# Two-layer trunk: three attention kinds, then a sixteen-expert gated MLP

A Trainium2 kernel in raw Bass, and a series of changes to it. Each change is traced through the code, then its result is given.

Each of two layers normalises the rows, projects them with `in_units`, runs three kinds of attention heads, projects back with `out_units`, and then sends tokens through sixteen experts in rounds of up to 64 slots per expert. SP streams weight units of 2048 columns into `ring`: four slots in `raw`, and during the expert phase four more in `spare`. The scalar engine's `cut` copies each half unit into `wh`, the vector engine's `cut` puts the remainder into `wl`, and the tensor engine multiplies both parts; `wh` and `wl` hold four halves. `lo_ready` tells SP and the tensor engine which halves are split, and `cut_free` tells the scalar engine which halves are used up. GpSimd gathers token rows for each expert and scatters `expert_out`, ordered by `xt_banked`, `out_ready` and `out_free`.

## The inputs

The reference program's inputs, by name, type and shape:

~~~text
x: float32 [1, 256, 2048]
attn_norm: float32 [2, 2048]
w_in: float32 [2, 2048, 6149]
b_forget: float32 [2, 5]
qnorm_diff: float32 [2, 64]
knorm_diff: float32 [2, 64]
lam_q1: float32 [2, 64]
lam_k1: float32 [2, 64]
lam_q2: float32 [2, 64]
lam_k2: float32 [2, 64]
subln_diff: float32 [2, 128]
onorm_sb: float32 [2, 128]
qnorm_fox: float32 [2, 128]
knorm_fox: float32 [2, 128]
onorm_fox: float32 [2, 128]
w_out: float32 [2, 2048, 2048]
ffn_norm: float32 [2, 2048]
w_router: float32 [2048, 16]
router_bias: float32 [16]
w_gate: float32 [2, 16, 2048, 512]
w_up: float32 [2, 16, 2048, 512]
w_down: float32 [2, 16, 512, 2048]
~~~

## The kernel

This version passes the check below. Parts that the changes do not touch are left out, as marked.

~~~python
from contextlib import ExitStack, contextmanager
import numpy as np
import concourse.bass as bass
from concourse import mybir
F32 = mybir.dt.float32
F32R = mybir.dt.float32r
I32 = mybir.dt.int32
U32 = mybir.dt.uint32
ALU = mybir.AluOpType
ACT = mybir.ActivationFunctionType
AX = mybir.AxisListType.X
P = 128
D, SEQ, DEPTH = 2048, 256, 2
NT = SEQ // P
NC = D // P
HD = 128
NH = D // HD
HB = HC = NH // 3
HA = NH - HB - HC
WIN = 3 * D
FPAD = HC + 1
NE, NG, F = 16, 4, D // 4
EG = NE // NG
EPS = 1e-6
SLOTS = P // 2
STACK = 2 * SLOTS
BIG = 1e30
NOWHERE = 1048576.0
COLS = 512
UNIT = 4 * COLS
HALF = UNIT // 2
PART = 2 * D * F // (P * UNIT)
IN_UNITS = WIN * D // (P * UNIT)
OUT_UNITS = D * D // (P * UNIT)
EXP_UNITS = 3 * D * F // (P * UNIT)
NBLOCKS = (IN_UNITS + OUT_UNITS) // 4
RAW = 4
DEEP = 8
CUT = 4
QA, KA, VA = 0, HA * HD, 2 * HA * HD
QB, KB, VB = 3 * HA * HD, (3 * HA + HB) * HD, (3 * HA + 2 * HB) * HD
QC = 3 * (HA + HB) * HD
KC, VC = QC + HC * HD, QC + 2 * HC * HD
HEADS = [(g, i) for i in range(HA) for g in "abc" if i < {"a": HA, "b": HB, "c": HC}[g]]
QKV = {"a": (QA, KA, VA), "b": (QB, KB, VB), "c": (QC, KC, VC)}
MIX = {"a": 0, "b": HA, "c": HA + HB}
HALVES_A = 4 * HA
NORMS = HALVES_A + 2 * HC
SPAN = P + SEQ
ROWS = (slice(0, P), slice(P, SPAN))
SM = {}
# ... lines 52 to 56 left out
SMALL = _at
CN = {}
# ... lines 59 to 64 left out
CONST = _at
XT = {False: {PART + 4: 0, 2 * PART + 1: 1}, True: {2: 0, PART + 2: 1}}
XT_MOVE = {f: {h + CUT + 1: g for h, g in at.items()} for f, at in XT.items()}
GATE_OUT = PART + CUT - 1
GATE_TURN = PART + 1
UP_OUT = CUT - 1
UP_TURN = 1
STORE = {2 * PART + CUT - 1: 0, 2 * PART + CUT: 1, 2 * PART + CUT + 1: 2, 2 * PART + CUT + 2: 3}
def shape_constants():
    t = np.zeros((P, CONST), np.float32)
    i, j = np.arange(P)[:, None], np.arange(P)[None, :]
    def put(name, v):
        t[:, CN[name][0]:CN[name][1]] = v
# ... lines 78 to 90 left out
    put("gcode", np.tile(NG - np.arange(NG), NT)[None, :])
    put("ecode", np.tile(NE - np.arange(NE), NT)[None, :])
    return t
FIXED = {
# ... lines 95 to 112 left out
class Tally:
    def __init__(self, e, sems, start=None, counted=()):
        self.e, self.sems = e, sems
        self.start = start or {}
# ... lines 117 to 123 left out
    def due(self, k, n=1):
        e = self.e
        self.n[k] = self.n.get(k, 0) + n
        if k in self.reg:
            if k not in self.base:
                self.base[k] = e.snap(self.reg[k])
            value = self.base[k] + self.n[k]
        else:
            a, b = FIXED[k]
            value = self.start.get(k, 0) + self.n[k] + self.layer * a
            if b:
                if "rounds" not in self.base:
                    self.base["rounds"] = e.snap(self.rounds)
                value = value + self.base["rounds"] * b
        return value
    def fence(self):
        self.e.sem_inc(self.sems["fence"], 1)
    def by(self, k, n):
        return self.due(k, n - self.n.get(k, 0))
    def ahead(self, k, n):
        value = self.due(k, n)
        self.n[k] -= n
        return value
    def settle(self):
        for k, r in self.reg.items():
            if self.n.get(k):
                self.e.reg_add(r, r, self.n[k])
                self.n[k] = 0
        self.base.clear()
    @contextmanager
    def loop(self, cm):
        self.fence()
        self.settle()
        fixed = {k: n for k, n in self.n.items() if k not in self.reg}
        with cm as i:
            self.base.clear()
            yield i
            self.settle()
            now = {k: n for k, n in self.n.items() if k not in self.reg}
            assert all(n == fixed.get(k, 0) for k, n in now.items()), (fixed, now)
    @contextmanager
    def layers(self):
        with self.loop(self.e.Fori(0, DEPTH)) as layer:
            self.layer = layer
            yield layer
            self.layer = 0
            for k, n in self.n.items():
                if k not in self.reg:
                    assert n <= FIXED[k][0], (k, n)
                    self.n[k] = 0
    @contextmanager
    def one_round(self):
        e = self.e
        go = e.alloc_register("go")
        self.fence()
        e.reg_mov(go, 1)
        self.settle()
        with self.loop(e.While(lambda: e.snap(go))):
            before = dict(self.n)
            yield
            e.wait_ge(self.sems["again_ready"], self.due("again_ready"))
            self.fence()
            e.reg_mov(go, e.value_load(self.again, min_val=0, max_val=1))
            if self.tells:
                e.sem_inc(self.sems["again_read"], 1)
            for k in self.n:
                if k not in self.reg:
                    assert self.n[k] - before.get(k, 0) in (0, FIXED[k][1]), (k, self.n[k])
                    self.n[k] = before.get(k, 0)
            e.reg_add(self.rounds, self.rounds, 1)
def trunk(nc, x_in, in_units, forget_w, out_units, expert_units, norms, small_in, const_in, router_in,
          rows_dram, picks_dram, out):
    with ExitStack() as ctx:
        def sb(name, shape, dt=F32):
            return ctx.enter_context(nc.sbuf_tensor(name, shape, dt))
        def sem(name):
            return ctx.enter_context(nc.semaphore(name))
        bank = [ctx.enter_context(nc.psum_tensor(f"bank{i}", [P, COLS], F32)) for i in range(8)]
# ... lines 202 to 208 left out
        wh = sb("wh", [P, CUT, HALF], F32R)
        wl = sb("wl", [P, CUT, HALF], F32R)
        const = sb("const", [P, CONST])
        small = sb("small", [P, SMALL])
        qkT = sb("qkT", [P, 2, 2, SEQ])
        wT = sb("wT", [P, 2, SPAN])
        actT = sb("actT", [P, F // P, STACK], F32R)
        fc = sb("fc", [P, NC, 2 * FPAD], F32R)
        fcr = sb("fcr", [P, NC, FPAD])
        rt = sb("rt", [P, NC, 2 * NE], F32R)
        stat = sb("stat", [P, 3, NT, NORMS])
        soft = sb("soft", [P, 3, 4, 4])
        logf = sb("logf", [P, 3, NT, HC])
# ... lines 222 to 228 left out
        turned_qk = qkT[:, :, :, :].rearrange("p a b n -> p (a b n)")
        def table(at, width, form=None, **sizes):
            ap = turned_qk[:, at:at + width]
            return ap.rearrange(form, **sizes) if form else ap
# ... lines 233 to 240 left out
        def cst(name):
            return const[:, CN[name][0]:CN[name][1]]
        def sml(name):
            return small[:, SM[name][0]:SM[name][1]]
# ... lines 245 to 249 left out
        router_raw = rows[:, 0, 0:NC * NE].rearrange("p (c n) -> p c n", c=NC)
        spare = proj[:, :, :].rearrange("p t n -> p (t n)")
        ring = [raw[:, j, :] for j in range(RAW)] + [spare[:, j * UNIT:(j + 1) * UNIT] for j in range(DEEP - RAW)]
        gathered = [spare[0:SLOTS, (4 + b) * D:(5 + b) * D] for b in range(2)]
        picked = [spare[:, k * D:(k + 1) * D] for k in range(2 * NT)]
        expert_out = [rows[0:SLOTS, b, :] for b in range(2)]
        lower = wide[0:SLOTS, :]
        stacked = [xh[:, b * (NC // 2):(b + 1) * (NC // 2), :].rearrange("p c (k n) -> p (c k) n", n=STACK)
                   for b in range(2)]
        turned_w = wT[:, :, :].rearrange("p a n -> p (a n)")
        wide_act = turned_w[:, 0:F]
        gate_act = turned_w[:, F:F + 4 * SLOTS]
        act = turned_qk[:, 592:592 + 4 * SLOTS]
        S = {n: sem(n) for n in (
            "start_landed x_landed out_stored router_ready hi_ready lo_ready cut_free block_out "
            "xt_banked xt_hi xt_lo gate_out gate_turned up_out up_turned sig_exp act_ready act_hi act_lo lower_ready "
            "sq_ready out_ready out_free proj_free "
            "act_done dve_done fence").split() + [k for k in FIXED if k not in ("cut_free", "block_out")]}
        for i in range(DEEP):
            S[f"raw_landed{i}"] = sem(f"raw_landed{i}")
        for i in range(2):
            S[f"gather_landed{i}"] = sem(f"gather_landed{i}")
            S[f"scattered{i}"] = sem(f"scattered{i}")
        def tally(e, start=None, counted=(), tells=True):
            t = Tally(e, S, start, counted)
            t.again, t.tells = again[0:1, 0:1], tells
            return t
        block = ctx.enter_context(nc.Block())
        @block.sync
        def _(e):
            e.dma_start(const[:, :], const_in).then_inc(S["start_landed"], 16)
            e.dma_start(router_raw, router_in).then_inc(S["start_landed"], 16)
            for t in range(NT):
                e.dma_start(x[:, t, :], x_in[t * P:(t + 1) * P, :]).then_inc(S["x_landed"], 16)
            t_ = tally(e, counted=("lo_ready", "proj_free"))
            def load(units, at, slots=RAW, behind=RAW):
                for j in range(slots):
                    e.wait_ge(S["lo_ready"], t_.due("lo_ready", 2) + 2 * (DEEP - (behind if j < RAW else slots)))
                    e.dma_start(ring[j], units[bass.ds(at + j, 1)].rearrange("o p n -> (o p) n"))\
                        .then_inc(S[f"raw_landed{j}"], 16)
            with t_.layers() as layer:
                with t_.loop(e.Fori(0, IN_UNITS // RAW)) as i:
                    load(in_units, layer * IN_UNITS + i * RAW)
                with t_.loop(e.Fori(0, OUT_UNITS // RAW)) as i:
                    load(out_units, layer * OUT_UNITS + i * RAW)
                e.wait_ge(S["proj_free"], t_.due("proj_free"))
                t_.fence()
                with t_.one_round():
                    load(expert_units, layer * (NE * EXP_UNITS), DEEP)
                    with t_.loop(e.Fori(1, NE * EXP_UNITS // DEEP)) as i:
                        load(expert_units, layer * (NE * EXP_UNITS) + i * DEEP, DEEP, DEEP)
            e.wait_ge(S["x_ready"], NT * (2 * DEPTH + 1))
            for t in range(NT):
                e.dma_start(out[t * P:(t + 1) * P, :], x[:, t, :]).then_inc(S["out_stored"], 16)
            e.wait_ge(S["out_stored"], 16 * NT)
        @block.gpsimd
        def _(e):
            t_ = tally(e, start={"out_ready": 1},
                       counted=("xt_banked", "out_ready", "scattered0", "scattered1"))
            with t_.layers() as layer:
                e.dma_start(small[:, :], small_in[bass.ds(layer, 1)].rearrange("o p n -> (o p) n"))\
                    .then_inc(S["small_landed"], 16)
                e.dma_start(fcr[:, :, :], forget_w[bass.ds(layer, 1)].rearrange("o p c n -> (o p) c n"))\
                    .then_inc(S["small_landed"], 16)
                for k in range(2):
                    if k == 1:
                        e.wait_ge(S["gain_free"], t_.due("gain_free"))
                        t_.fence()
                    e.dma_start(wide[:, :], norms[bass.ds(layer * 2 + k, 1)].to_broadcast([P, D]))\
                        .then_inc(S["gain_landed"], 16)
                    e.wait_ge(S["rows_ready"], t_.due("rows_ready", NT))
                    t_.fence()
                for t in range(NT):
                    e.dma_start(rows_dram[t * P:(t + 1) * P, :], rows[:, t, :]).then_inc(S["rows_stored"], 16)
                e.wait_ge(S["rows_stored"], t_.due("rows_stored", 16 * NT))
                t_.fence()
                def gather(k):
                    e.indirect_dma_start(gathered[k % 2], None, rows_dram[:, :],
                                         bass.IndirectOffsetOnAxis(ap=tok_at[0:SLOTS, k % NE, :], axis=0),
                                         bounds_check=SEQ - 1, oob_is_err=False)\
                        .then_inc(S[f"gather_landed{k % 2}"], 16)
                def scatter(k):
                    e.wait_ge(S["out_ready"], t_.due("out_ready"))
                    t_.fence()
                    e.indirect_dma_start(picks_dram[:, :],
                                         bass.IndirectOffsetOnAxis(ap=put_at[0:SLOTS, k, :], axis=0),
                                         expert_out[k % 2], None,
                                         bounds_check=2 * SEQ - 1, oob_is_err=False)\
                        .then_inc(S[f"scattered{k % 2}"], 16)
                def freed(k):
                    e.wait_ge(S[f"scattered{k % 2}"], t_.due(f"scattered{k % 2}", 16))
                    t_.fence()
                    e.sem_inc(S["out_free"], 1)
                with t_.one_round():
                    e.wait_ge(S["tables_ready"], t_.due("tables_ready"))
                    t_.fence()
                    gather(0)
                    gather(1)
                    for k in range(NE + 2):
                        if k < NE:
                            e.wait_ge(S["xt_banked"], t_.due("xt_banked", 2))
                            t_.fence()
                        if k + 2 < NE:
                            gather(k + 2)
                        if k >= 3:
                            freed(k - 3)
                        if k >= 2:
                            scatter(k - 2)
                    freed(NE - 1)
                for k in range(2 * NT):
                    e.dma_start(picked[k], picks_dram[k * P:(k + 1) * P, :])\
                        .then_inc(S[f"picks_landed{k // NT}"], 16)
        @block.scalar
        def _(e):
            act_ = nc.scalar.activation
            t_ = tally(e, start={"block_out": 2, "out_ready": 0}, counted=(
                "cut_free", "block_out", *(f"raw_landed{j}" for j in range(DEEP)),
                "xt_banked", "gate_turned", "act_ready", "out_ready", "act_done"))
            def cut(h, slots=RAW, first=0):
                j = (first + h // 2) % slots
                if h % 2 == 0:
                    e.wait_ge(S[f"raw_landed{j}"], t_.due(f"raw_landed{j}", 16))
                e.wait_ge(S["cut_free"], t_.due("cut_free"))
                act_(wh[:, h % CUT, :], ring[j][:, h % 2 * HALF:(h % 2 + 1) * HALF], ACT.Copy)\
                    .then_inc(S["hi_ready"], 1)
            def root(n):
                e.wait_ge(S["log_ready"], t_.due("log_ready"))
                act_(stat[:, 1, :, 0:n], stat[:, 0, :, 0:n], ACT.Ln).then_inc(S["act_done"], 1)
                e.wait_ge(S["act_done"], t_.due("act_done"))
                act_(stat[:, 1, :, 0:n], stat[:, 1, :, 0:n], ACT.Exp, scale=-0.5).then_inc(S["root_ready"], 1)
            def norm_rows():
# ... lines 381 to 383 left out
                for g in range(NC // 2):
                    e.wait_ge(S["t_banked"], t_.due("t_banked"))
                    act_(xh[:, 2 * g:2 * g + 2, :], bank[4 + g % 4][:, :].rearrange("p (c n) -> p c n", c=2),
                         ACT.Copy).then_inc(S["t_hi"], 1)
            e.wait_ge(S["start_landed"], 32)
            act_(rt[:, :, 0:NE], router_raw, ACT.Copy).then_inc(S["router_ready"], 1)
            e.wait_ge(S["router_ready"], 2)
            e.wait_ge(S["x_landed"], 16 * NT)
            with t_.layers():
                e.wait_ge(S["x_ready"], t_.due("x_ready", NT))
                norm_rows()
                e.wait_ge(S["small_landed"], t_.due("small_landed", 32))
                act_(fc[:, :, 0:FPAD], fcr[:, :, :], ACT.Copy).then_inc(S["f_hi"], 1)
                e.wait_ge(S["lam_dots"], t_.due("lam_dots"))
                act_(lam[:, 0:2], lam[:, 0:2], ACT.Exp).then_inc(S["lam_exp"], 1)
                def block_cut(behind=None):
                    for h in range(2 * RAW):
                        cut(h)
                        if h == 5 and behind is not None:
                            squares(*behind)
                def squares(j, b):
                    e.wait_ge(S["block_out"], t_.due("block_out"))
                    t_.fence()
                    for t in range(NT):
                        last = act_(rows[:, t, b * COLS:(b + 1) * COLS], proj[:, t, bass.ds(j * COLS, COLS)],
                                    ACT.Square)
                    last.then_inc(S["sq_ready"], 1)
# ... lines 411 to 417 left out
                e.wait_ge(S["f_ready"], t_.due("f_ready"))
                act_(logf[:, 1, :, :], logf[:, 1, :, :], ACT.Exp).then_inc(S["act_done"], 1)
                e.wait_ge(S["act_done"], t_.due("act_done"))
                act_(logf[:, 1, :, :], logf[:, 1, :, :], ACT.Ln, bias=1.0).then_inc(S["f_log"], 1)
                e.wait_ge(S["d_banked"], t_.due("d_banked"))
                act_(dcum[:, :, :], bank[6][:, 0:NT * HC].rearrange("p (t h) -> p t h", t=NT), ACT.Copy)\
                    .then_inc(S["d_ready"], 1)
                e.wait_ge(S["d_turned"], t_.due("d_turned"))
                act_(ndcT[:, :], bank[6][0:HC, 0:SEQ], ACT.Copy, scale=-1.0).then_inc(S["dT_ready"], 1)
                def query(i):
                    g, _ = HEADS[i]
                    e.wait_ge(S["q_banked"], t_.by("q_banked", i + 1))
                    scale = {"a": sml("gqa"), "b": float(HD) ** -0.5, "c": sml("gqc")}[g]
                    act_(qkT[:, i % 2, 0, :], bank[4][:, 0:SEQ], ACT.Copy, scale=scale)\
                        .then_inc(S["qT_ready"], 1)
                def scores(i):
                    g, _ = HEADS[i]
                    b = i % 2
                    if g == "b":
                        e.wait_ge(S["s_banked"], t_.by("s_banked", i + 1))
                        if i >= 2:
                            e.wait_ge(S["m_banked"], t_.by("m_banked", i - 1))
                        act_(score[:, b, 0, :], bank[2 * b][:, 0:SPAN], ACT.Copy).then_inc(S["z_ready"], 1)
                        act_(score[:, b, 1, :], bank[2 * b][:, 0:SPAN], ACT.Abs).then_inc(S["act_done"], 1)
                        e.wait_ge(S["act_done"], t_.due("act_done"))
                        act_(score[:, b, 1, :], score[:, b, 1, :], ACT.Exp, scale=-1.0)\
                            .then_inc(S["act_done"], 1)
                        e.wait_ge(S["act_done"], t_.due("act_done"))
                        act_(score[:, b, 1, :], score[:, b, 1, :], ACT.Ln, bias=1.0)\
                            .then_inc(S["soft_ready"], 1)
# ... lines 448 to 456 left out
                def turned(i):
# ... lines 458 to 463 left out
                    e.wait_ge(S["m_banked"], t_.by("m_banked", i + 1))
                    act_(wT[:, b, :], bank[6][:, 0:SPAN], ACT.Copy).then_inc(S["wT_ready"], 1)
                def output(i):
                    g, h = HEADS[i]
# ... lines 468 to 497 left out
                with t_.loop(e.Fori(0, OUT_UNITS // RAW)):
                    for h in range(2 * RAW):
                        cut(h)
                e.wait_ge(S["block_out"], t_.due("block_out", OUT_UNITS // RAW))
                e.wait_ge(S["x_ready"], t_.due("x_ready", NT))
                norm_rows()
                e.wait_ge(S["r_summed"], t_.due("r_summed"))
                act_(route[:, 0, :, :], route[:, 0, :, :], ACT.Exp, scale=-1.0).then_inc(S["r_exp"], 1)
                def rows_hi(b, g):
                    e.wait_ge(S["xt_banked"], t_.due("xt_banked"))
                    act_(stacked[b][:, 8 * g:8 * g + 8, 0:SLOTS],
                         bank[7][:, :].rearrange("p (c n) -> p c n", n=SLOTS), ACT.Copy).then_inc(S["xt_hi"], 1)
                def gate_out():
                    act_(wide_act, bank[0][:, :], ACT.Copy).then_inc(S["gate_out"], 1)
                def gate_exp():
                    e.wait_ge(S["gate_turned"], t_.due("gate_turned"))
                    act_(gate_act, bank[6][:, 0:4 * SLOTS], ACT.Exp, scale=-1.0).then_inc(S["sig_exp"], 1)
                def up_out(k):
                    act_(wide_act, bank[1][:, :], ACT.Copy,
                         scale=slots[:, bass.ds(k, 1), 2:3].rearrange("p a b -> p (a b)"))\
                        .then_inc(S["up_out"], 1)
                def act_hi():
                    e.wait_ge(S["act_ready"], t_.due("act_ready"))
                    act_(actT[:, :, 0:SLOTS], act.rearrange("p (c n) -> p c n", n=SLOTS), ACT.Copy)\
                        .then_inc(S["act_hi"], 1)
                def store(k):
                    if k == 0:
                        e.wait_ge(S["out_ready"], t_.due("out_ready"))
                    act_(lower[:, k * COLS:(k + 1) * COLS], bank[2 + k][SLOTS:STACK, :], ACT.Copy)\
                        .then_inc(S["lower_ready"], 1)
                def step(b, k, first=False, last=False):
                    at = 0 if first or b == 1 else 4
                    for h in range((2 if first else 3) * PART):
                        cut(h, DEEP, at)
                        if h == UP_OUT and not first:
                            up_out(k - 1)
                        if h == UP_OUT + 2 and not first:
                            act_hi()
                        if h == GATE_OUT:
                            gate_out()
                        if h == GATE_OUT + 2:
                            gate_exp()
                        if h in XT_MOVE[first] and not last:
                            rows_hi(1 - b, XT_MOVE[first][h])
                        if h in STORE and not first:
                            store(STORE[h])
                with t_.one_round():
                    for g in range(2):
                        rows_hi(0, g)
                    step(0, 0, first=True)
                    with t_.loop(e.Fori(0, NE // 2 - 1)) as i:
                        step(1, i * 2 + 1)
                        step(0, i * 2 + 2)
                    step(1, NE - 1, last=True)
                    for h in range(PART):
                        cut(h, DEEP, 4)
                        if h == UP_OUT:
                            up_out(NE - 1)
                            act_hi()
                    e.wait_ge(S["cut_free"], t_.ahead("cut_free", CUT))
                    for k in range(4):
                        store(k)
        @block.tensor
        def _(e):
            mm = nc.tensor.matmul
            t_ = tally(e, start={"lo_ready": 2 * DEEP},
                       counted=("lo_ready", "block_out", "xt_lo", "gate_out", "up_out", "act_lo", "out_ready",
                                "gather_landed0", "gather_landed1"))
            def three(out, at, tok, rh, rl, start, stop):
                mm(out, xh[:, at, tok], rh, start=start, stop=False)
                mm(out, xh[:, at, tok], rl, start=False, stop=False)
                return mm(out, xl[:, at, tok], rh, start=False, stop=stop)
# ... lines 570 to 597 left out
            def blocks():
                for b in range(2):
                    e.wait_ge(S["block_out"], t_.due("block_out"))
                    for h in range(2 * RAW):
                        e.wait_ge(S["lo_ready"], t_.due("lo_ready"))
                        for c in range(2):
                            k = slice(c * COLS, (c + 1) * COLS)
# ... lines 605 to 609 left out
            def turn(i):
                g, h = HEADS[i]
                for k, done in enumerate(("q_banked", "k_banked")):
                    at = QKV[g][k] + h * HD
                    for t in range(NT):
                        last = e.transpose(bank[4 + k][:, t * P:(t + 1) * P], proj[:, t, at:at + HD], ident)
                    last.then_inc(S[done], 1)
# ... lines 617 to 669 left out
                              proj[:, u, at:at + HD], start=(u == 0), stop=(u == 1))
                last.then_inc(S["o_banked"], 1)
            def turn_gathered(b, g):
                if g == 0:
                    e.wait_ge(S[f"gather_landed{b}"], t_.due(f"gather_landed{b}", 16))
                e.wait_ge(S["xt_lo"], t_.due("xt_lo"))
                t_.fence()
                for c in range(8):
                    at = (8 * g + c) * P
                    last = e.transpose(bank[7][:, c * SLOTS:(c + 1) * SLOTS], gathered[b][:, at:at + P],
                                       ident[0:SLOTS, 0:SLOTS])
                last.then_inc(S["xt_banked"], 1)
            def turn_act(at, out, turned):
                e.wait_ge(S[out], t_.due(out))
                for k in range(F // P):
                    last = mm(bank[6][:, at + k * SLOTS:at + (k + 1) * SLOTS], wide_act[:, k * P:(k + 1) * P],
                              cst("fold"), start=True, stop=True)
                last.then_inc(S[turned], 1)
            def up_half(b, m, h):
                e.wait_ge(S["lo_ready"], t_.due("lo_ready"))
                for c in range(2):
                    k = slice(c * COLS, (c + 1) * COLS)
# ... lines 692 to 696 left out
            def down_half(h):
                if h == 0:
                    e.wait_ge(S["out_ready"], t_.due("out_ready"))
                    e.wait_ge(S["act_lo"], t_.due("act_lo"))
                e.wait_ge(S["lo_ready"], t_.due("lo_ready"))
                k = h // 2
                for c in range(2):
                    r = slice(c * COLS, (c + 1) * COLS)
                    o = bank[2 + 2 * (h % 2) + c][:, :]
                    mm(o, actT[:, k, :], wh[:, h % CUT, r], start=(k == 0), stop=False)
                    last = mm(o, actT[:, k, :], wl[:, h % CUT, r], start=False, stop=(k == 3))
                last.then_inc(S["cut_free"], 1)
            def step(b, first=False, last=False):
                for h in range((2 if first else 3) * PART):
                    if h < PART:
                        up_half(b, 0, h)
                    elif h < 2 * PART and not first:
                        down_half(h - PART)
                    else:
                        up_half(b, 1, h % PART)
                    if h == UP_TURN and not first:
                        turn_act(4 * SLOTS, "up_out", "up_turned")
                    if h == GATE_TURN:
                        turn_act(0, "gate_out", "gate_turned")
                    if h in XT[first] and not last:
                        turn_gathered(1 - b, XT[first][h])
                if not last:
                    e.wait_ge(S["xt_lo"], t_.ahead("xt_lo", 1))
            e.sem_inc(S["cut_free"], CUT)
            e.wait_ge(S["start_landed"], 32)
            e.wait_ge(S["router_ready"], 2)
            with t_.layers():
# ... lines 729 to 772 left out
                with t_.one_round():
# ... lines 774 to 780 left out
                    for g in range(2):
                        turn_gathered(0, g)
                    e.wait_ge(S["xt_lo"], t_.ahead("xt_lo", 1))
                    step(0, first=True)
                    with t_.loop(e.Fori(0, NE // 2 - 1)):
# ... lines 786 to 792 left out
        def _(e):
            v = nc.vector
            t_ = tally(e, start={"cut_free": CUT, "block_out": 2}, tells=False,
                       counted=("hi_ready", "sq_ready", "xt_hi", "sig_exp", "act_hi", "up_turned", "lower_ready",
                                "out_free", "dve_done"))
            def cut(h, slots=RAW, first=0):
                e.wait_ge(S["hi_ready"], t_.due("hi_ready"))
                v.tensor_tensor(wl[:, h % CUT, :],
                                ring[(first + h // 2) % slots][:, h % 2 * HALF:(h % 2 + 1) * HALF],
                                wh[:, h % CUT, :].bitcast(F32), ALU.subtract).then_inc(S["lo_ready"], 1)
            def blocks(n, empty, summed=None):
                def one(behind):
                    for h in range(2 * RAW):
                        cut(h)
                        if h == 3 and behind is not None:
                            empty(*behind)
                        if h == 7 and behind is not None and summed:
                            summed(*behind)
# ... lines 811 to 814 left out
                one((n - 2, 0))
                e.wait_ge(S["cut_free"], t_.due("cut_free", 2 * RAW * n))
                empty(n - 1, 1)
                if summed:
                    summed(n - 1, 1)
                e.wait_ge(S["block_out"], t_.due("block_out", n))
            def refine(n, scale):
                for k, (a, b) in scale.items():
# ... lines 823 to 853 left out
            def scaled_heads(ap, r, n):
                view = ap.rearrange("p (h n) -> p h n", h=n)
                width = view.shape[2]
                return v.tensor_tensor(view, view, r.unsqueeze(2).to_broadcast([P, n, width]), ALU.mult)
            e.wait_ge(S["start_landed"], 32)
            e.wait_ge(S["router_ready"], 1)
            v.tensor_tensor(rt[:, :, NE:2 * NE], router_raw, rt[:, :, 0:NE].bitcast(F32), ALU.subtract)\
                .then_inc(S["router_ready"], 1)
            e.wait_ge(S["router_ready"], 2)
            e.wait_ge(S["x_landed"], 16 * NT)
            e.sem_inc(S["lo_ready"], 2 * DEEP)
            e.sem_inc(S["block_out"], 2)
            e.sem_inc(S["x_ready"], NT)
            e.sem_inc(S["again_read"], 4)
            e.sem_inc(S["out_ready"], 1)
            e.sem_inc(S["xt_lo"], 1)
            e.sem_inc(S["out_free"], 2)
            with t_.layers():
# ... lines 872 to 881 left out
                for k in range(2):
# ... lines 883 to 885 left out
                    if k == 0:
                        ins.then_inc(S["dve_done"], 1)
                        e.wait_ge(S["dve_done"], t_.due("dve_done"))
                ins.then_inc(S["lam_dots"], 1)
                e.wait_ge(S["lam_exp"], t_.due("lam_exp"))
                v.tensor_tensor(lam[:, 2:3], lam[:, 0:1], lam[:, 1:2], ALU.subtract).then_inc(S["dve_done"], 1)
# ... lines 892 to 894 left out
                def to_proj(j, b):
                    for t in range(NT):
                        last = v.tensor_scalar(proj[:, t, bass.ds(j * COLS, COLS)], bank[2 * b + t][:, :],
                                               1.0, None, ALU.mult)
                    last.then_inc(S["block_out"], 1)
                def sum_squares(j, b):
                    e.wait_ge(S["sq_ready"], t_.due("sq_ready"))
# ... lines 902 to 915 left out
                for t in range(NT):
                    scaled_heads(proj[:, t, 0:HALVES_A * 64], stat[:, 2, t, 0:HALVES_A], HALVES_A)
                    ins = scaled_heads(proj[:, t, QC:QC + 2 * HC * HD], stat[:, 2, t, HALVES_A:NORMS], 2 * HC)
                ins.then_inc(S["head_norms"], 1)
                e.wait_ge(S["f_banked"], t_.due("f_banked"))
                for t in range(NT):
                    ins = v.tensor_tensor(logf[:, 0, t, :], bank[4 + t][:, 0:HC], sml("bf"), ALU.add)
                ins.then_inc(S["dve_done"], 1)
                e.wait_ge(S["dve_done"], t_.due("dve_done"))
                for t in range(NT):
                    ins = v.tensor_tensor(logf[:, 0, t, :], bank[4 + t][:, FPAD:FPAD + HC], logf[:, 0, t, :],
                                          ALU.add)
                ins.then_inc(S["dve_done"], 1)
                e.wait_ge(S["dve_done"], t_.due("dve_done"))
                v.scalar_tensor_tensor(out=logf[:, 1, :, :], in0=logf[:, 0, :, :], scalar=-1.0,
# ... lines 931 to 936 left out
                def key(i):
                    g, _ = HEADS[i]
                    e.wait_ge(S["k_banked"], t_.by("k_banked", i + 1))
                    gain = {"a": sml("gka"), "b": 1.0, "c": sml("gkc")}[g]
                    v.tensor_scalar(qkT[:, i % 2, 1, :], bank[5][:, 0:SEQ], gain, None, ALU.mult)\
                        .then_inc(S["kT_ready"], 1)
                def scores(i):
# ... lines 944 to 967 left out
                    else:
# ... lines 969 to 972 left out
                        ins = v.scalar_tensor_tensor(out=s[:, 2 * P:SPAN], in0=lg[:, 2 * P:SPAN],
                                                     scalar=dcum[:, 1, h:h + 1], in1=cst("causal"),
                                                     op0=ALU.add, op1=ALU.add)
                    ins.then_inc(S["dve_done"], 1)
                    e.wait_ge(S["dve_done"], t_.due("dve_done"))
                    for t, r in enumerate(ROWS):
# ... lines 979 to 1044 left out
                def to_x(j, b):
                    for t in range(NT):
                        c = bass.ds(j * COLS, COLS)
                        last = v.tensor_tensor(x[:, t, c], bank[2 * b + t][:, :], x[:, t, c], ALU.add)
                    last.then_inc(S["block_out"], 1)
                blocks(OUT_UNITS // 4, to_x)
                e.sem_inc(S["x_ready"], NT)
                norm_rows()
                R = lambda k: route[:, k, :, :]
                G = lambda k: route[:, k, :, :].rearrange("p t (g n) -> p (t g) n", n=EG)
                def over(ap, n):
                    return ap.unsqueeze(2).to_broadcast([P, ap.shape[1], n])
                e.wait_ge(S["r_banked"], t_.due("r_banked"))
                for t in range(NT):
                    ins = v.tensor_copy(route[:, 0, t, :], bank[t][:, NE:2 * NE])
                ins.then_inc(S["dve_done"], 1)
                e.wait_ge(S["dve_done"], t_.due("dve_done"))
                for t in range(NT):
                    ins = v.tensor_tensor(route[:, 0, t, :], bank[t][:, 0:NE], route[:, 0, t, :], ALU.add)
                ins.then_inc(S["r_summed"], 1)
                e.wait_ge(S["r_exp"], t_.due("r_exp"))
                v.tensor_scalar(R(0), R(0), 1.0, None, ALU.add).then_inc(S["dve_done"], 1)
# ... lines 1067 to 1134 left out
                def rows_lo(b, g):
                    e.wait_ge(S["xt_hi"], t_.due("xt_hi"))
                    k = slice(8 * g, 8 * g + 8)
                    v.tensor_tensor(stacked[b][:, k, SLOTS:STACK], bank[7][:, :].rearrange("p (c n) -> p c n", n=SLOTS),
                                    stacked[b][:, k, 0:SLOTS].bitcast(F32), ALU.subtract).then_inc(S["xt_lo"], 1)
                def gate_plus():
                    e.wait_ge(S["sig_exp"], t_.due("sig_exp"))
                    v.tensor_scalar(gate_act, gate_act, 1.0, None, ALU.add).then_inc(S["dve_done"], 1)
                def gate_inverse():
                    e.wait_ge(S["dve_done"], t_.due("dve_done"))
                    v.reciprocal(gate_act, gate_act).then_inc(S["dve_done"], 1)
                def gate_silu():
                    e.wait_ge(S["dve_done"], t_.due("dve_done"))
                    v.tensor_tensor(gate_act, bank[6][:, 0:4 * SLOTS], gate_act, ALU.mult).then_inc(S["dve_done"], 1)
                def gated():
                    e.wait_ge(S["dve_done"], t_.due("dve_done"))
                    e.wait_ge(S["up_turned"], t_.due("up_turned"))
                    v.tensor_tensor(act, gate_act, bank[6][:, 4 * SLOTS:8 * SLOTS], ALU.mult)\
                        .then_inc(S["act_ready"], 1)
                def act_lo():
                    e.wait_ge(S["act_hi"], t_.due("act_hi"))
                    v.tensor_tensor(actT[:, :, SLOTS:STACK], act.rearrange("p (c n) -> p c n", n=SLOTS),
                                    actT[:, :, 0:SLOTS].bitcast(F32), ALU.subtract).then_inc(S["act_lo"], 1)
                def store(b, k):
                    if k == 0:
                        e.wait_ge(S["out_free"], t_.due("out_free"))
                    c = slice(k * COLS, (k + 1) * COLS)
                    e.wait_ge(S["lower_ready"], t_.due("lower_ready"))
                    ins = v.tensor_tensor(expert_out[b][:, c], bank[2 + k][0:SLOTS, :], lower[:, c], ALU.add)
                    if k == 3:
                        ins.then_inc(S["out_ready"], 1)
                def step(b, first=False, last=False):
                    at = 0 if first or b == 1 else 4
                    for h in range((2 if first else 3) * PART):
                        cut(h, DEEP, at)
                        if h == UP_OUT + 1 and not first:
                            gated()
                        if h == UP_OUT + 3 and not first:
                            act_lo()
                        if h == GATE_OUT + 3:
                            gate_plus()
                        if h == GATE_OUT + 4:
                            gate_inverse()
                        if h == GATE_OUT + 4 if first else h == GATE_OUT + 5:
                            gate_silu()
                        if h in XT_MOVE[first] and not last:
                            rows_lo(1 - b, XT_MOVE[first][h])
                        if h - 1 in STORE and not first:
                            store(1 - b, STORE[h - 1])
                with t_.one_round():
                    e.wait_ge(S["again_read"], t_.due("again_read", 4))
                    v.tensor_scalar(left[:, :], left[:, :], -float(SLOTS), None, ALU.add).then_inc(S["dve_done"], 1)
                    e.wait_ge(S["dve_done"], t_.due("dve_done"))
                    v.tensor_reduce(more[0:1, 0:1], left[0:1, :], AX, ALU.max).then_inc(S["dve_done"], 1)
                    e.wait_ge(S["dve_done"], t_.due("dve_done"))
# ... lines 1190 to 1213 left out
                    with t_.loop(e.Fori(0, NE // 2 - 1)):
                        step(1)
                        step(0)
                    step(1, last=True)
                    for h in range(PART):
                        cut(h, DEEP, 4)
                        if h == UP_OUT:
                            gated()
                            act_lo()
                    for k in range(4):
                        store(1, k)
                for k in range(2):
                    e.wait_ge(S[f"picks_landed{k}"], t_.due(f"picks_landed{k}", 16 * NT))
                    for t in range(NT):
                        ins = v.tensor_tensor(x[:, t, :], x[:, t, :], picked[k * NT + t], ALU.add)
                    ins.then_inc(S["dve_done"], 1)
                    e.wait_ge(S["dve_done"], t_.due("dve_done"))
                e.sem_inc(S["x_ready"], NT)
_INS = ("x", "in_units", "forget_w", "out_units", "expert_units", "norms", "small", "const", "router")
def kernel(x, attn_norm, w_in, b_forget, qnorm_diff, knorm_diff, lam_q1, lam_k1, lam_q2, lam_k2,
# ... lines 1234 to 1240 left out
    def by_columns(w):
        lead, n = w.shape[:-2], w.shape[-1] // COLS
        w = w.reshape(-1, D // (4 * P), 4, P, n, COLS)
        return np.ascontiguousarray(w.transpose(0, 4, 1, 3, 2, 5)).reshape(*lead, n * (D // (4 * P)), P, UNIT)
# ... lines 1245 to 1252 left out
    def put(name, a):
        small[:, :, SM[name][0]:SM[name][1]] = a
    for name, a, times in (("gqa", qnorm_diff, 2), ("gka", knorm_diff, 2), ("gqc", qnorm_fox, 1),
                           ("gkc", knorm_fox, 1), ("goa", subln_diff, 1), ("gob", onorm_sb, 1),
                           ("goc", onorm_fox, 1)):
        put(name, np.tile(np.asarray(a), (1, times))[:, :, None])
# ... lines 1259 to 1272 left out
    args = [nc.dram_tensor(k, a.shape, mybir.dt.from_np(a.dtype), kind="ExternalInput").ap()
            for k, a in arrays.items()]
    rows_dram = nc.dram_tensor("expert_rows", (SEQ, D), F32, kind="Internal").ap()
    picks_dram = nc.dram_tensor("picks", (2 * SEQ, D), F32, kind="Internal").ap()
    out = nc.dram_tensor("out_rows", (SEQ, D), F32, kind="ExternalOutput").ap()
# ... lines 1278 to 1281 left out
~~~

## The check

Each version is built for the chip and then run in the instruction-level simulator with its race detector on. The run must end, and the outputs must be finite and agree with the reference within bounds. A version can fail by a data race (a PSUM bank conflict among them), a semaphore race, a deadlock, NaN or inf, wrong values, a read of memory that it has not written, or a refusal by the build. The simulator fills memory that was never written with NaN and refuses most reads of bytes that still belong to an earlier tile.

## Change 1, to the kernel above

~~~diff
--- before.py
+++ after.py
@@ -282,9 +282,9 @@
             for t in range(NT):
                 e.dma_start(x[:, t, :], x_in[t * P:(t + 1) * P, :]).then_inc(S["x_landed"], 16)
             t_ = tally(e, counted=("lo_ready", "proj_free"))
-            def load(units, at, slots=RAW, behind=RAW):
+            def load(units, at, slots=RAW):
                 for j in range(slots):
-                    e.wait_ge(S["lo_ready"], t_.due("lo_ready", 2) + 2 * (DEEP - (behind if j < RAW else slots)))
+                    e.wait_ge(S["lo_ready"], t_.due("lo_ready", 2) + 2 * (DEEP - slots))
                     e.dma_start(ring[j], units[bass.ds(at + j, 1)].rearrange("o p n -> (o p) n"))\
                         .then_inc(S[f"raw_landed{j}"], 16)
             with t_.layers() as layer:
@@ -295,9 +295,8 @@
                 e.wait_ge(S["proj_free"], t_.due("proj_free"))
                 t_.fence()
                 with t_.one_round():
-                    load(expert_units, layer * (NE * EXP_UNITS), DEEP)
-                    with t_.loop(e.Fori(1, NE * EXP_UNITS // DEEP)) as i:
-                        load(expert_units, layer * (NE * EXP_UNITS) + i * DEEP, DEEP, DEEP)
+                    with t_.loop(e.Fori(0, NE * EXP_UNITS // DEEP)) as i:
+                        load(expert_units, layer * (NE * EXP_UNITS) + i * DEEP, DEEP)
             e.wait_ge(S["x_ready"], NT * (2 * DEPTH + 1))
             for t in range(NT):
                 e.dma_start(out[t * P:(t + 1) * P, :], x[:, t, :]).then_inc(S["out_stored"], 16)
@@ -553,6 +552,7 @@
                         cut(h, DEEP, 4)
                         if h == UP_OUT:
                             up_out(NE - 1)
+                        if h == UP_OUT + 2:
                             act_hi()
                     e.wait_ge(S["cut_free"], t_.ahead("cut_free", CUT))
                     for k in range(4):
@@ -673,7 +673,6 @@
                 if g == 0:
                     e.wait_ge(S[f"gather_landed{b}"], t_.due(f"gather_landed{b}", 16))
                 e.wait_ge(S["xt_lo"], t_.due("xt_lo"))
-                t_.fence()
                 for c in range(8):
                     at = (8 * g + c) * P
                     last = e.transpose(bank[7][:, c * SLOTS:(c + 1) * SLOTS], gathered[b][:, at:at + P],
@@ -1217,8 +1216,9 @@
                     step(1, last=True)
                     for h in range(PART):
                         cut(h, DEEP, 4)
-                        if h == UP_OUT:
+                        if h == UP_OUT + 1:
                             gated()
+                        if h == UP_OUT + 3:
                             act_lo()
                     for k in range(4):
                         store(1, k)
~~~

The change gives every expert load in the sync engine one wait formula, moves `act_hi`, `gated` and `act_lo` to later halves of the closing down projection, and drops the fence in `turn_gathered`. Two things are to be checked: whether the first expert load into `ring[0..3]` waits for the last `out_units` cuts, and whether `act_hi` runs before any closing `cut` whose `cut_free` wait depends on it.

SP's tally adds 2 per load, and the vector engine starts `lo_ready` at 16. The first layer has 48 + 16 = 64 loads ahead of the experts. Load 64 waits for 128 + 8 = 136, which is 120 cuts, or 60 units. The first expert load is number 65. Its due value is 130 and `2 * (DEEP - slots)` is 0, so its wait is already met. `ring[0]` holds unit 61, from the last `out_units` block, whose cuts are numbers 121 and 122. `proj_free` concerns `proj`, while `ring[0]` is `raw[:, 0, :]`. The DMA is therefore not ordered behind the vector engine's `cut(0)` of that unit and can overwrite a slot still being read.

In the closing loop `act_hi` now follows `cut(5)`. Closing `cut(4)` needs the `cut_free` of `down_half(0)`, which waits for `act_lo`, which waits for `act_hi`. That circle is a second fault, a deadlock. The closing loop runs after the expert loads have begun, so the race on `raw` is met first.

Verdict: it fails with a data race.

Result: the version failed with a data race.

~~~text
RaceCondition: Single-core race (core 0)
WRITE(raw) without proper synchronization with prior op READ(raw) which is DVE instruction #386, but this WRITE is only synchronized with DVE instructions through #385. The current op is SDMA packets on HWDGE queue of SP (qSPDynamicHW) engines 0,1,2,3,4,5,6,7,8,9,10,11,12,13,14,15 (#68 on engine 0).
Prior Instruction I-5730 : DVE TensorTensor wait:S[hi_ready]>=R[DVE_tmp_5727] out=[dt.float32r@wl_set:[[4096, 128], [1, 1024]]] in=[dt.float32@raw_set:[[8192, 128], [1, 1024]], dt.float32@wh_set:[[4096, 128], [1, 1024]]] op=AluOpType.subtract  update:S[lo_ready]++1
[cut]
~~~

## Change 2, to the kernel above

~~~diff
--- before.py
+++ after.py
@@ -282,9 +282,9 @@
             for t in range(NT):
                 e.dma_start(x[:, t, :], x_in[t * P:(t + 1) * P, :]).then_inc(S["x_landed"], 16)
             t_ = tally(e, counted=("lo_ready", "proj_free"))
-            def load(units, at, slots=RAW, behind=RAW):
+            def load(units, at, slots=RAW):
                 for j in range(slots):
-                    e.wait_ge(S["lo_ready"], t_.due("lo_ready", 2) + 2 * (DEEP - (behind if j < RAW else slots)))
+                    e.wait_ge(S["lo_ready"], t_.due("lo_ready", 2) + 2 * (DEEP - slots))
                     e.dma_start(ring[j], units[bass.ds(at + j, 1)].rearrange("o p n -> (o p) n"))\
                         .then_inc(S[f"raw_landed{j}"], 16)
             with t_.layers() as layer:
@@ -295,9 +295,8 @@
                 e.wait_ge(S["proj_free"], t_.due("proj_free"))
                 t_.fence()
                 with t_.one_round():
-                    load(expert_units, layer * (NE * EXP_UNITS), DEEP)
-                    with t_.loop(e.Fori(1, NE * EXP_UNITS // DEEP)) as i:
-                        load(expert_units, layer * (NE * EXP_UNITS) + i * DEEP, DEEP, DEEP)
+                    with t_.loop(e.Fori(0, NE * EXP_UNITS // DEEP)) as i:
+                        load(expert_units, layer * (NE * EXP_UNITS) + i * DEEP, DEEP)
             e.wait_ge(S["x_ready"], NT * (2 * DEPTH + 1))
             for t in range(NT):
                 e.dma_start(out[t * P:(t + 1) * P, :], x[:, t, :]).then_inc(S["out_stored"], 16)
@@ -553,6 +552,7 @@
                         cut(h, DEEP, 4)
                         if h == UP_OUT:
                             up_out(NE - 1)
+                        if h == UP_OUT + 2:
                             act_hi()
                     e.wait_ge(S["cut_free"], t_.ahead("cut_free", CUT))
                     for k in range(4):
@@ -1217,8 +1217,9 @@
                     step(1, last=True)
                     for h in range(PART):
                         cut(h, DEEP, 4)
-                        if h == UP_OUT:
+                        if h == UP_OUT + 1:
                             gated()
+                        if h == UP_OUT + 3:
                             act_lo()
                     for k in range(4):
                         store(1, k)
~~~

The change folds the first expert load into the loop under a single `lo_ready` formula, and moves `act_hi`, `gated` and `act_lo` to later halves of the closing loop. Two things are to be checked: whether the closing `cut` calls ahead of `act_hi` can get `cut_free` without `down_half(0)`, and whether `ring[0..3]` are refilled only after both engines have read the last `out_units`.

The tensor engine grants `CUT` = 4 on `cut_free` at the start, so the scalar engine's `cut` of a half needs the half four places earlier to be used. Closing `cut(0)` to `cut(3)` rest on the preceding step, but `cut(4)` needs closing half 0, which `down_half(0)` uses only after `act_lo`. The vector engine raises `act_lo` behind `act_hi`, and the scalar engine now issues `act_hi` after `cut(5)`. The vector engine itself stops in its own `cut(4)`, waiting for `hi_ready`. The circle is closed: a deadlock.

The refill comes earlier in the run. `lo_ready` starts at 16. Load 64, the last of `out_units` in the first layer, waits for 128 + 8 = 136, or 120 cuts. Load 65, the first expert load, waits for 130 + 0, which is already passed. `ring[0]` still holds unit 61, split by cuts 121 and 122, which would take `lo_ready` to 138. SP therefore writes `raw[:, 0, :]` without order against the vector engine's read of it, and this data race is met before the deadlock.

Verdict: it fails with a data race.

Result: the version failed with a data race.

~~~text
RaceCondition: Single-core race (core 0)
WRITE(raw) without proper synchronization with prior op READ(raw) which is DVE instruction #386, but this WRITE is only synchronized with DVE instructions through #385. The current op is SDMA packets on HWDGE queue of SP (qSPDynamicHW) engines 0,1,2,3,4,5,6,7,8,9,10,11,12,13,14,15 (#68 on engine 0).
Prior Instruction I-5738 : DVE TensorTensor wait:S[hi_ready]>=R[DVE_tmp_5735] out=[dt.float32r@wl_set:[[4096, 128], [1, 1024]]] in=[dt.float32@raw_set:[[8192, 128], [1, 1024]], dt.float32@wh_set:[[4096, 128], [1, 1024]]] op=AluOpType.subtract  update:S[lo_ready]++1
[cut]
~~~

## Change 3, to the kernel above

~~~diff
--- before.py
+++ after.py
@@ -212,7 +212,7 @@
         small = sb("small", [P, SMALL])
         qkT = sb("qkT", [P, 2, 2, SEQ])
         wT = sb("wT", [P, 2, SPAN])
-        actT = sb("actT", [P, F // P, STACK], F32R)
+        actT = sb("actT", [P, F // P, 3 * SLOTS], F32R)
         fc = sb("fc", [P, NC, 2 * FPAD], F32R)
         fcr = sb("fcr", [P, NC, FPAD])
         rt = sb("rt", [P, NC, 2 * NE], F32R)
@@ -253,7 +253,6 @@
         gathered = [spare[0:SLOTS, (4 + b) * D:(5 + b) * D] for b in range(2)]
         picked = [spare[:, k * D:(k + 1) * D] for k in range(2 * NT)]
         expert_out = [rows[0:SLOTS, b, :] for b in range(2)]
-        lower = wide[0:SLOTS, :]
         stacked = [xh[:, b * (NC // 2):(b + 1) * (NC // 2), :].rearrange("p c (k n) -> p (c k) n", n=STACK)
                    for b in range(2)]
         turned_w = wT[:, :, :].rearrange("p a n -> p (a n)")
@@ -262,7 +261,7 @@
         act = turned_qk[:, 592:592 + 4 * SLOTS]
         S = {n: sem(n) for n in (
             "start_landed x_landed out_stored router_ready hi_ready lo_ready cut_free block_out "
-            "xt_banked xt_hi xt_lo gate_out gate_turned up_out up_turned sig_exp act_ready act_hi act_lo lower_ready "
+            "xt_banked xt_hi xt_lo gate_out gate_turned up_out up_turned sig_exp act_ready act_hi act_lo "
             "sq_ready out_ready out_free proj_free "
             "act_done dve_done fence").split() + [k for k in FIXED if k not in ("cut_free", "block_out")]}
         for i in range(DEEP):
@@ -362,9 +361,9 @@
         @block.scalar
         def _(e):
             act_ = nc.scalar.activation
-            t_ = tally(e, start={"block_out": 2, "out_ready": 0}, counted=(
+            t_ = tally(e, start={"block_out": 2}, counted=(
                 "cut_free", "block_out", *(f"raw_landed{j}" for j in range(DEEP)),
-                "xt_banked", "gate_turned", "act_ready", "out_ready", "act_done"))
+                "xt_banked", "gate_turned", "act_ready", "out_free", "act_done"))
             def cut(h, slots=RAW, first=0):
                 j = (first + h // 2) % slots
                 if h % 2 == 0:
@@ -518,13 +517,15 @@
                         .then_inc(S["up_out"], 1)
                 def act_hi():
                     e.wait_ge(S["act_ready"], t_.due("act_ready"))
-                    act_(actT[:, :, 0:SLOTS], act.rearrange("p (c n) -> p c n", n=SLOTS), ACT.Copy)\
-                        .then_inc(S["act_hi"], 1)
-                def store(k):
+                    for at in (STACK, 0):
+                        ins = act_(actT[:, :, at:at + SLOTS], act.rearrange("p (c n) -> p c n", n=SLOTS), ACT.Copy)
+                    ins.then_inc(S["act_hi"], 1)
+                def store(b, k):
                     if k == 0:
-                        e.wait_ge(S["out_ready"], t_.due("out_ready"))
-                    act_(lower[:, k * COLS:(k + 1) * COLS], bank[2 + k][SLOTS:STACK, :], ACT.Copy)\
-                        .then_inc(S["lower_ready"], 1)
+                        e.wait_ge(S["out_free"], t_.due("out_free"))
+                    ins = act_(expert_out[b][:, k * COLS:(k + 1) * COLS], bank[2 + k][0:SLOTS, :], ACT.Copy)
+                    if k == 3:
+                        ins.then_inc(S["out_ready"], 1)
                 def step(b, k, first=False, last=False):
                     at = 0 if first or b == 1 else 4
                     for h in range((2 if first else 3) * PART):
@@ -540,7 +541,7 @@
                         if h in XT_MOVE[first] and not last:
                             rows_hi(1 - b, XT_MOVE[first][h])
                         if h in STORE and not first:
-                            store(STORE[h])
+                            store(1 - b, STORE[h])
                 with t_.one_round():
                     for g in range(2):
                         rows_hi(0, g)
@@ -556,7 +557,7 @@
                             act_hi()
                     e.wait_ge(S["cut_free"], t_.ahead("cut_free", CUT))
                     for k in range(4):
-                        store(k)
+                        store(1, k)
         @block.tensor
         def _(e):
             mm = nc.tensor.matmul
@@ -703,8 +704,9 @@
                 for c in range(2):
                     r = slice(c * COLS, (c + 1) * COLS)
                     o = bank[2 + 2 * (h % 2) + c][:, :]
-                    mm(o, actT[:, k, :], wh[:, h % CUT, r], start=(k == 0), stop=False)
-                    last = mm(o, actT[:, k, :], wl[:, h % CUT, r], start=False, stop=(k == 3))
+                    mm(o, actT[:, k, 0:STACK], wh[:, h % CUT, r], start=(k == 0), stop=False)
+                    mm(o, actT[:, k, 0:STACK], wl[:, h % CUT, r], start=False, stop=False)
+                    last = mm(o, actT[:, k, SLOTS:SLOTS + STACK], wh[:, h % CUT, r], start=False, stop=(k == 3))
                 last.then_inc(S["cut_free"], 1)
             def step(b, first=False, last=False):
                 for h in range((2 if first else 3) * PART):
@@ -1155,14 +1157,6 @@
                     e.wait_ge(S["act_hi"], t_.due("act_hi"))
                     v.tensor_tensor(actT[:, :, SLOTS:STACK], act.rearrange("p (c n) -> p c n", n=SLOTS),
                                     actT[:, :, 0:SLOTS].bitcast(F32), ALU.subtract).then_inc(S["act_lo"], 1)
-                def store(b, k):
-                    if k == 0:
-                        e.wait_ge(S["out_free"], t_.due("out_free"))
-                    c = slice(k * COLS, (k + 1) * COLS)
-                    e.wait_ge(S["lower_ready"], t_.due("lower_ready"))
-                    ins = v.tensor_tensor(expert_out[b][:, c], bank[2 + k][0:SLOTS, :], lower[:, c], ALU.add)
-                    if k == 3:
-                        ins.then_inc(S["out_ready"], 1)
                 def step(b, first=False, last=False):
                     at = 0 if first or b == 1 else 4
                     for h in range((2 if first else 3) * PART):
@@ -1179,8 +1173,6 @@
                             gate_silu()
                         if h in XT_MOVE[first] and not last:
                             rows_lo(1 - b, XT_MOVE[first][h])
-                        if h - 1 in STORE and not first:
-                            store(1 - b, STORE[h - 1])
                 with t_.one_round():
                     e.wait_ge(S["again_read"], t_.due("again_read", 4))
                     v.tensor_scalar(left[:, :], left[:, :], -float(SLOTS), None, ALU.add).then_inc(S["dve_done"], 1)
@@ -1220,8 +1212,6 @@
                         if h == UP_OUT:
                             gated()
                             act_lo()
-                    for k in range(4):
-                        store(1, k)
                 for k in range(2):
                     e.wait_ge(S[f"picks_landed{k}"], t_.due(f"picks_landed{k}", 16 * NT))
                     for t in range(NT):
~~~

The change widens `actT` to hold high, low and high parts, adds a third matmul to `down_half`, and has the scalar engine alone store `expert_out`, without `lower`. Two things are to be checked: whether partitions `0:SLOTS` of the output banks receive all three products, and whether `store` writes `expert_out[b]` only after its earlier scatter and signals `out_ready` once the banks are read.

`actT` now has 192 columns per chunk: `act_hi` writes the high part at 128:192 and at 0:64, and `act_lo` writes the low part at 64:128. The first matmul, over 0:128, gives output partitions 0:64 high times `wh`. The second adds high times `wl`. The third takes 64:192, so the same partitions receive low times `wh`. Only the first starts the group at `k == 0`, and only the third stops it at `k == 3`. Partitions 0:64 hold all three products. The scalar queue is strict FIFO (the Trainium skill, "PSUM — Partial Sum Buffer"), so `act_hi`'s increment on its second copy follows both.

`store` begins after `cut(19)`, whose `cut_free` covers half 15, `down_half(7)`; the closing `store` has its own `cut_free` wait. In the first round expert k's `store` waits for `out_free` at k + 1. Two were given at the start, so `freed(k - 2)` has passed, and that scatter used the same `expert_out` buffer. `out_ready` rises on the fourth copy, after banks 2 to 5 are read. The next `down_half(0)` and `scatter(k)` wait for it.

Verdict: it passes the check.

Result: the version passed the check.

## Change 4, to the kernel above

~~~diff
--- before.py
+++ after.py
@@ -295,9 +295,8 @@
                 e.wait_ge(S["proj_free"], t_.due("proj_free"))
                 t_.fence()
                 with t_.one_round():
-                    load(expert_units, layer * (NE * EXP_UNITS), DEEP)
-                    with t_.loop(e.Fori(1, NE * EXP_UNITS // DEEP)) as i:
-                        load(expert_units, layer * (NE * EXP_UNITS) + i * DEEP, DEEP, DEEP)
+                    with t_.loop(e.Fori(0, NE * EXP_UNITS // DEEP)) as i:
+                        load(expert_units, layer * (NE * EXP_UNITS) + i * DEEP, DEEP)
             e.wait_ge(S["x_ready"], NT * (2 * DEPTH + 1))
             for t in range(NT):
                 e.dma_start(out[t * P:(t + 1) * P, :], x[:, t, :]).then_inc(S["out_stored"], 16)
~~~

The change folds the first expert load into the loop, so that every pass calls `load` with `DEEP` slots and the default `behind=RAW`. Two things are to be checked: whether each DMA into `ring[j]` waits until both cuts of that slot's previous unit are done, and whether the `lo_ready` value awaited for slots below `RAW` can be reached from units already loaded.

Number the loads m from 0. Load m waits for `lo_ready` at 2m + 2 + 8 in slots 0 to 3, and at 2m + 2 in slots 4 to 7. With the vector engine's initial 16, these are 2m − 6 cuts, through unit m − 4, and 2m − 14 cuts, through unit m − 8. In the first pass of a layer's first round `ring[0..3]` hold the last four `out_units`, which are m − 4, and `spare` is guarded by `proj_free`. In every later pass, of this round or a following one, each slot held unit m − 8, which both values cover. A vector `cut` waits for `hi_ready`, so `lo_ready` covers the scalar engine's read as well.

Unit m − 4 went into slots 4 to 7 one pass earlier, and SP issued that load before load m. Its cuts need `raw_landed` of that unit and `cut_free` from halves four back. Inside a step the tensor engine's turns look ahead by two halves: after half 1 to `up_out` behind `cut(3)`, after half 9 to `gate_out` behind `cut(11)`. In the closing loop `down_half(0)` needs closing `cut(3)`, by way of `act_lo`. None of these needs unit m or a later one, so the stricter value is reached.

Verdict: it passes the check.

Result: the version passed the check.
